# A change to a kernel

A Trainium2 kernel in Tile. Each change is traced through the code before it is run; then its result is given, and at the end why.

## The inputs

From the reference program:

~~~python
D_MODEL = 1024
BATCH = 1
SEQ = 1024
DEPTH = 2
GRID_W = 64
CTX_LEN = 256
D_MIX = D_MODEL
CONV_WIDTH = D_MIX // 4
CONV_KERNEL = 31
ATTN_WIDTH = D_MIX // 2
ATTN_HEAD_DIM = 64
ATTN_HEADS = ATTN_WIDTH // ATTN_HEAD_DIM
ATTN_KV_HEADS = 2
ATTN_GROUP = ATTN_HEADS // ATTN_KV_HEADS
ATTN_WINDOW = 128
ATTN_BLOCK = 128
ROPE_THETA = 10000.0
GLA_WIDTH = D_MIX - CONV_WIDTH - ATTN_WIDTH
GLA_HEADS = 4
GLA_DV = GLA_WIDTH // GLA_HEADS
GLA_DK = GLA_DV // 2
GLA_LOW_RANK = 16
GLA_TAU = 16.0
GLA_CHUNK = 64
NORM_EPS = 1e-6
NEG_INF = -1e30
F32 = jnp.float32
IN_COLUMNS = (
    ('a_val', CONV_WIDTH), ('a_glu', CONV_WIDTH), ('a_gate', CONV_WIDTH),
    ('b_q', ATTN_WIDTH), ('b_k', ATTN_KV_HEADS * ATTN_HEAD_DIM), ('b_v', ATTN_KV_HEADS * ATTN_HEAD_DIM), ('b_gate', ATTN_WIDTH),
    ('c_q', GLA_HEADS * GLA_DK), ('c_k', GLA_HEADS * GLA_DK), ('c_v', GLA_WIDTH),
    ('c_lr_f', GLA_LOW_RANK), ('c_lr_b', GLA_LOW_RANK), ('c_gate', GLA_WIDTH),
)
CHUNK = 64
def setup_inputs(seed=0):
    out = dict(first_inputs(seed))
    for name, value in second_inputs(seed + 1).items():
        if name != "x":
            out[name + "_2"] = value
    return out
def setup_inputs(seed=0):
    import zlib
    import numpy as np
    out = dict(_drawn_inputs(seed))
    spreads = {}
    factors = {'norm1_g_2': 4.268,
     'a_vnorm_g_2': 24.273,
     'a_bs_2': 7.157,
     'b_scale_2': 5.646,
     'c_norm_g_2': 8.0,
     'norm2_g_2': 5.067,
     'conv_b_2': 8.0}
    for name, (base, spread) in spreads.items():
        noise = np.random.default_rng([zlib.crc32(name.encode()), seed]).standard_normal(out[name].shape)
        drawn = base * np.exp(spread * noise) if base else spread * noise
        out[name] = jnp.asarray(drawn.astype(out[name].dtype))
    for name, factor in factors.items():
        out[name] = (out[name] * factor).astype(out[name].dtype)
    return out
~~~

## The kernel

This version passes the check below. Parts that the changes do not touch are left out, as marked.

~~~python
from contextlib import ExitStack, contextmanager
from itertools import chain
import numpy as np
import concourse.bass as bass
import concourse.tile as tile
from concourse import mybir
F32 = mybir.dt.float32
F32R = mybir.dt.float32r
U8 = mybir.dt.uint8
AF = mybir.ActivationFunctionType
ALU = mybir.AluOpType
AX = mybir.AxisListType
PSUM = bass.MemoryType.PSUM
DRAM = bass.MemoryType.DRAM
D = 1024
S = 1024
NC = 256
T = NC + S
# ... lines 19 to 58 left out
def run(steps):
    for _ in steps:
# ... lines 61 to 72 left out
def f(ap):
    return ap.bitcast(F32)
class Net:
    def __init__(self, tc, I, out, dbg=None):
        self.tc, self.nc, self.I, self.out = tc, tc.nc, I, out
# ... lines 78 to 82 left out
    def pool(self, name, bufs=1, **kw):
        return self.es.enter_context(self.tc.tile_pool(name=name, bufs=bufs, **kw))
    def setup(self):
# ... lines 86 to 93 left out
        self.psC = self.pool("psC", 3, space=PSUM)
        self.banks = [(self.psA, "mm")]
        self.all_banks = [(self.psC, "sc"), (self.psA, "mm"), (self.psB, "ax"), (self.psC, "sc"), (self.psA, "mm"),
                          (self.psB, "ax"), (self.psC, "sc"), (self.psA, "mm")]
# ... lines 98 to 108 left out
        for l in range(2):
# ... lines 110 to 112 left out
            self.lw.append(lw)
# ... lines 114 to 118 left out
        nc.sync.dma_start(out=self.sink, in_=self.I["sink"].broadcast_to([128, 16]))
# ... lines 120 to 132 left out
        self.ks_d = d.tile([2, 2, 2, 32, T], F32, name="ks_d")
        self.gg_d = d.tile([10, 128, 256], F32, name="gg_d")
        self.vs_d = d.tile([128, 10, 128], F32, name="vs_d")
# ... lines 136 to 138 left out
    def right(self, name, bufs=1):
        return self.tc.tile_pool(name=name, bufs=bufs, side="right", reuse_waits="tile")
    def in_order(self):
        return self.tc.manual_schedule(engines={self.nc.tensor.engine})
# ... lines 143 to 152 left out
    def rsqrt(self, out, x, inv):
        nc = self.nc
        nc.vector.tensor_scalar(out, x, inv, EPS, op0=ALU.mult, op1=ALU.add)
# ... lines 156 to 170 left out
    def load_w(self, src, n, pool=None):
# ... lines 172 to 175 left out
        for o in range(0, n, 512):
            c = slice(o, min(o + 512, n))
# ... lines 178 to 194 left out
    def gemm_seq(self, items, lag, nk=8, first=()):
        late = []
        for i, (src, acts, evac) in enumerate(items):
            w = first[i] if i < len(first) else self.load_w(src.rearrange("p k c -> p (k c)"), nk * 128)
            self.products(w, acts[:1], evac, nk)
            late.append((w, acts[1:], evac, nk))
# ... lines 201 to 209 left out
    def products(self, w, acts, evac, nk):
        hi, lo = w
        for key, a, n in acts:
            ps = self.bank(self.banks)
            for k in range(nk):
                c = slice(k * 128, k * 128 + 128)
# ... lines 216 to 225 left out
    def gemm_tm(self, name, src, n, toks, evac, between={}):
# ... lines 227 to 229 left out
        for grp in [toks[:n1]] + [[t] for t in toks[n1:n2]] + [toks[n2:]]:
            ps = [self.psA.tile([128, 512], F32, name="mm", tag="mm") for t in grp]
            for k in range(8):
                wh, wl = ws[k // 2]
                c = slice((k % 2) * n, (k % 2) * n + n)
# ... lines 235 to 242 left out
    def sums(self, st, acc, n):
        for j in range(n // 128):
            self.nc.tensor.matmul(st[:, j:j + 1], acc[:, j * 128:j * 128 + 128], self.ones[:, 0:1], start=True, stop=True)
    def spread(self, r, n):
# ... lines 247 to 251 left out
        for j in range(n // 128):
            nc.tensor.transpose(bc[:, j * 128:j * 128 + 128], r[:, j:j + 1].broadcast_to([128, 128]), self.ident)
# ... lines 254 to 256 left out
    def rstd(self, acc, n, inv):
        st = self.psB.tile([128, 512], F32, name="ax", tag="ax")
        self.sums(st, acc, n)
        rs = self.sm.tile([128, 8], F32, name="rs")
        self.rsqrt(rs[:, :n // 128], st[:, :n // 128], inv)
# ... lines 262 to 270 left out
    def apply_norm(self, x, bc, n, g, shift, pool):
        nc = self.nc
        t = self.nm.tile([128, 512], F32, name="nt", bufs=2)
        nc.vector.scalar_tensor_tensor(t[:, :n], x, g, bc, op0=ALU.mult, op1=ALU.mult)
# ... lines 275 to 283 left out
    def silu2(self, out, x, tanh_tmp):
        nc = self.nc
        nc.scalar.activation(tanh_tmp, x, AF.Tanh, scale=0.5)
        nc.vector.scalar_tensor_tensor(out, tanh_tmp, 1.0, x, op0=ALU.add, op1=ALU.mult)
# ... lines 288 to 297 left out
    def mods(self, blocks, bufs=4, MG=4):
        nc = self.nc
        pool, tag = (self.psC, "sc") if blocks[0] == (0, 2) else (self.psB, "ax")
        with self.right(f"wm{blocks[0][0]}{blocks[0][1]}", bufs) as wm:
            for o in range(0, len(blocks), MG):
# ... lines 303 to 315 left out
                for g, (l, j) in enumerate(grp):
                    c = slice(4 * j, 4 * j + 4)
                    mc = self.mc[l]
                    nc.vector.tensor_tensor(
                        mc[:, :, c], pt[:, :, 32 * g:32 * g + 2].rearrange("p i t -> p t i"),
                        self.col("b_mod", l * 24 + 4 * j, 4).unsqueeze(1).broadcast_to([128, 2, 4]), op=ALU.add)
                    if j in (2, 3):
                        nc.vector.tensor_scalar_add(mc[:, :, c], mc[:, :, c], 1.0)
    def layer1(self, l, mc, H, Hc, first=()):
        nc, tc, I = self.nc, self.tc, self.I
        last = l == 1
        lat = [(0, H[0], 512), (1, H[1], 512)]
        both = lat + [(2, Hc, 256)]
        al = lat if last else both
        W = I["w_fm1"][l]
        rng = {0: (NC, 512), 1: (NC + 512, 512), 2: (0, 256)}
        def toks(ctx):
            out = []
            if ctx:
                for j in range(2):
                    out.append((j, lambda k, j=j: (Hc[k][0][:, j * 128:j * 128 + 128], Hc[k][1][:, j * 128:j * 128 + 128])))
            for j in range(8):
                out.append((2 + j, lambda k, j=j: tuple(a[:, (j % 4) * 128:(j % 4) * 128 + 128] for a in H[j // 4][k])))
            return out
        with ExitStack() as es:
            go = es.enter_context(self.right(f"go{l}"))
            with self.right(f"cv{l}") as cp:
                conv, taps = self.conv_in(l, W, al, cp, first)
                self.pace = 1
                self.qk(l, W, both, al, rng)
                with self.right(f"pj{l}", 2) as pj, self.norm_scratch(f"c{l}"), self.right(f"cl{l}") as cl:
                    self.side, self.pace = chain(taps, self.conv_out(l, conv, cl)), 2
                    C = self.gla_proj(l, W, both, al, toks, rng, go, pj)
# ... lines 349 to 363 left out
            with tc.tile_pool(name=f"g2{l}", bufs=1, reuse_waits="tile") as g2, \
                    tc.tile_pool(name=f"g3{l}", bufs=2, reuse_waits="tile") as g3, \
                    tc.tile_pool(name=f"at1{l}", bufs=1, reuse_waits="tile") as a1:
                keys = self.gla_tail(l, C, g2, g3, lambda: self.attention_in(a1))
                self.attention(l, *keys)
    def conv_in(self, l, W, al, one, first):
# ... lines 370 to 379 left out
        with self.right(f"cth{l}", 6) as cp:
            for c in range(2):
                th = {}
                def ev_glu(key, ps, n, th=th):
                    th[key] = cp.tile([128, 512], F32, name="gth")
                    nc.scalar.activation(th[key][:, :n], ps, AF.Tanh, scale=0.5)
                def ev_val(key, ps, n, c=c, th=th):
                    u = U[(0 if key < 2 else 2), c]
                    o = 15 + (key * 512 if key < 2 else 0)
                    nc.vector.scalar_tensor_tensor(u[:, o:o + n], th[key][:, :n], 1.0, ps, op0=ALU.add, op1=ALU.mult)
                items += [(W[2 + c], al, ev_glu), (W[c], al, ev_val)]
            if l == 0:
                self.banks = [(self.psA, "mm"), (self.psC, "sc")]
            conv = groups, U
            taps = self.conv_taps(l, conv, one)
            self.ticks, self.side, self.pace = [None] * TB[l], taps, 3
            self.gemm_seq(items, LAG if l else LAG0, first=first)
            self.banks = [(self.psA, "mm")]
        return conv, taps
    def conv_taps(self, l, conv, one):
        nc = self.nc
        groups, U = conv
        wh = one.tile([128, 2, 31], F32, name="wh")
        o, _ = COLS["conv_w"]
        nc.vector.tensor_scalar_mul(
            wh, self.cols[:, o + 62 * l:o + 62 * l + 62].rearrange("p (c j) -> p c j", c=2), 0.5)
        self.A = {}
        for key, n in groups:
            for c in range(2):
                a = one.tile([128, n], F32, name=f"ca{key}{c}")
                u = U[key, c]
                self.not_before(nc.vector.tensor_scalar(a, u[:, 0:n], wh[:, c, 0:1], self.col("conv_b", 2 * l + c),
                                                        op0=ALU.mult, op1=ALU.add))
                for j in range(1, 31):
                    self.not_before(nc.vector.scalar_tensor_tensor(a, u[:, j:j + n], wh[:, c, j:j + 1], a,
                                                                   op0=ALU.mult, op1=ALU.add))
                    if n == S or j % 2 == 0:
                        yield
                self.A[key, c] = a
    def conv_out(self, l, conv, cp):
        nc = self.nc
        groups, A = conv[0], self.A
        lw, om = self.lw[l], self.om
        def part(key, h0, w):
            mu = self.psB.tile([128, 512], F32, name="ax", tag="ax")
            for c in range(2):
                self.not_before(nc.tensor.matmul(mu[:, :w], om, A[key, c][:, h0:h0 + w], start=c == 0, stop=c == 1))
            acc = cp.tile([128, 512], F32, name="cacc", bufs=1)
            for c in range(2):
                a = A[key, c][:, h0:h0 + w]
                nc.vector.tensor_sub(a, a, mu[:, :w])
                self.sq_acc(acc, a, w, c)
            yield
            r = self.rstd(acc, w, 1.0 / 256)
            yield
            bc = self.spread(r, w)
            for c in range(2):
                a = A[key, c][:, h0:h0 + w]
                nc.vector.tensor_mul(a, a, bc)
                t = cp.tile([128, 512], F32, name="ct", bufs=1)
                nc.gpsimd.tensor_scalar(a, a, lw[:, c:c + 1], lw[:, 2 + c:3 + c], op0=ALU.mult, op1=ALU.add)
                nc.scalar.activation(t[:, :w], a, AF.Tanh)
                nc.vector.scalar_tensor_tensor(a, t[:, :w], 1.0, a, op0=ALU.add, op1=ALU.mult)
                dst = self.y_d[c, :, h0:h0 + w] if key < 2 else self.yc_d[c]
                nc.sync.dma_start(out=dst, in_=a)
            yield
        for key, n in groups:
            for h0 in range(0, n, 512):
                yield from part(key, h0, min(512, n))
    def gla_proj(self, l, W, both, al, toks, rng, gp, gt):
        nc, I = self.nc, self.I
        last = l == 1
        cv = gp.tile([128, 10, 256], F32, name="cv")
        q = gp.tile([128, T], F32, name="gq")
        k = gp.tile([128, T], F32, name="gk")
        lr = gp.tile([128, 10, 32], F32, name="lr")
        def ev_v(j, ps):
            vt = gt.tile([128, 128], F32, name="vt")
            nc.scalar.copy(vt, ps[:, 0:128])
            nc.sync.dma_start(out=self.vs_d[:, j, :], in_=vt)
            nc.scalar.copy(cv[:, j, :], ps[:, 128:384])
        def ev_q(key, ps, n):
            o, _ = rng[key]
            nc.scalar.mul(q[:, o:o + n], ps, 32.0 ** -0.5)
        def ev_k(key, ps, n):
            o, _ = rng[key]
            nc.scalar.copy(k[:, o:o + n], ps)
        nw = gt.tile([128, 256], F32, name="gnw", bufs=1)
        nc.sync.dma_start(out=nw, in_=I["gla_norm"][l:l + 1].broadcast_to([128, 256]))
        def ev_g(j, ps):
            nc.vector.tensor_copy(lr[:, j, :], ps[:, 256:288])
            if not last or j >= 2:
                g = gt.tile([128, 256], F32, name="ggt")
                self.silu2(g, ps[:, 0:256], g)
                nc.gpsimd.tensor_mul(g, g, nw)
                nc.sync.dma_start(out=self.gg_d[j], in_=g)
        self.gemm_tm("tm2", I["w_tm2"][l], 288, toks(True), ev_g)
        self.pace = 3
        self.gemm_fm(W[12], both, ev_k)
        self.gemm_fm(W[11], al, ev_q)
        self.gemm_tm("tm1", I["w_tm1"][l], 384, toks(True), ev_v)
        return cv, q, k, lr
    def gla_prep(self, l, C, es, between):
        gp = es.enter_context(self.right(f"gp{l}"))
        with self.right(f"gt{l}", 4) as gt:
            self.gla_prep_(l, C, gp, gt, between)
    def gla_prep_(self, l, C, gp, gt, between):
        nc, tc, I = self.nc, self.tc, self.I
        cv, q, k, lr = C
        last = l == 1
        mk = gp.tile([128, 2, 128], U8, name="gmk")
# ... lines 491 to 498 stand in the diff
        scm = gt.tile([128, T], mybir.dt.bfloat16, name="scanm", bufs=1)
        nc.gpsimd.memset(scm, 1.0)
        nc.gpsimd.memset(ch(scm)[:, :, 0:1], 0.0)
        Vz = [gt.tile([128, 4, 2, 64], F32, name="Vz", bufs=2) for i in range(2)]
        for t in Vz:
            nc.gpsimd.memset(t, 0.0)
        LA = [gt.tile([128, T], F32, name="la", tag="g5") for d in range(2)]
        B = [gt.tile([128, T], F32, name="gb", tag="g5") for d in range(2)]
        for o, n in [(0, 256), (256, 512), (768, 512)]:
            pt = self.psC.tile([128, 512], F32, name="sc", tag="sc")
            for j in range(n // 128):
                nc.tensor.transpose(pt[:32, j * 128:j * 128 + 128], lr[:, o // 128 + j, :], self.ident)
            lt = gt.tile([32, 512], F32, name="lrT", bufs=1)
            nc.scalar.copy(lt[:, :n], pt[:32, :n])
            for d in range(2):
                ps = self.psC.tile([128, 512], F32, name="sc", tag="sc")
                nc.tensor.matmul(ps[:, :n], wu[:, d, :], lt[:, :n], start=True, stop=True)
                bu = self.col("b_up", 2 * l + d)
                nc.scalar.activation(B[d][:, o:o + n], ps[:, :n], AF.Abs, bias=bu)
                nc.vector.tensor_scalar(LA[d][:, o:o + n], ps[:, :n], bu, 0.0, op0=ALU.add, op1=ALU.min)
        for d in range(2):
            nc.scalar.activation(B[d], B[d], AF.Exp, scale=-1.0)
        for d in range(2):
            nc.scalar.activation(B[d], B[d], AF.Ln, bias=1.0)
        DEC = []
        for d in range(2):
            kst, b = LA[d], B[d]
            nc.vector.tensor_sub(kst, kst, b)
            if d == 0:
                nc.vector.tensor_tensor_scan(b, scm, kst, 0.0, op0=ALU.mult, op1=ALU.add)
                bl = ch(b)[:, :, 63:64]
            else:
                nc.vector.tensor_tensor_scan(b[:, ::-1], scm, kst[:, ::-1], 0.0, op0=ALU.mult, op1=ALU.add)
                bl = ch(b)[:, :, 0:1]
            dec = gp.tile([128, 20, 1], F32, name=f"dec{d}")
            nc.scalar.activation(dec, bl, AF.Exp, scale=1.0 / 16)
            nc.vector.tensor_tensor(ch(kst), bl.broadcast_to([128, 20, 64]), ch(b), op=ALU.subtract)
            nc.scalar.activation(kst, kst, AF.Exp, scale=1.0 / 16)
            nc.gpsimd.tensor_mul(kst, kst, k)
            DEC.append(dec)
        between(range(GS))
        SS = [gp.tile([128, 20, 64], F32, name=f"S{d}") for d in range(2)]
        orders = [list(range(20)), [3, 2, 1, 0] + list(range(19, 3, -1))]
        for tt in range(10):
            vz = Vz[tt % 2]
            for c2 in range(2):
                r = slice(64 * c2, 64 * c2 + 64)
                nc.vector.tensor_copy(vz[r, :, c2, :], cv[r, tt, :].rearrange("p (h d) -> p h d", h=4))
            pt = self.psC.tile([128, 512], F32, name="sc", tag="sc")
            for d in range(2):
                nc.tensor.transpose(pt[:, d * 128:d * 128 + 128], LA[d][:, tt * 128:tt * 128 + 128], self.ident)
            kt = gt.tile([128, 2, 128], F32, name="kt", bufs=2)
            nc.scalar.copy(kt, pt[:, :256].rearrange("p (d f) -> p d f", d=2))
            st = self.psB.tile([128, 2, 2, 64], F32, name="ax", tag="ax")
            with self.in_order():
                for d in range(2):
                    for h in range(4):
                        r = slice(32 * h, 32 * h + 32)
                        nc.tensor.matmul(st[r, d].rearrange("p c d -> p (c d)"), kt[:, d, r],
                                         vz[:, h].rearrange("p c d -> p (c d)"), start=True, stop=True)
            for d in range(2):
                nx = [orders[d][x + 1] if x < 19 else None for x in (orders[d].index(2 * tt), orders[d].index(2 * tt + 1))]
                if None not in nx and nx[1] == nx[0] + 1:
                    nc.scalar.copy(SS[d][:, nx[0]:nx[0] + 2, :], st[:, d])
                else:
                    for c2 in range(2):
                        if nx[c2] is not None:
                            nc.scalar.copy(SS[d][:, nx[c2], :], st[:, d, c2])
        for x in range(1, 19):
            for d in range(2):
                c, nx = orders[d][x], orders[d][x + 1]
                nc.vector.scalar_tensor_tensor(SS[d][:, nx, :], SS[d][:, c, :], DEC[d][:, c, :], SS[d][:, nx, :],
                                               op0=ALU.mult, op1=ALU.add)
        between(range(GS, 6))
        QI, KI = [], []
        for d in range(2):
            b = B[d]
            o0 = NC if last else 0
            eq = gp.tile([128, T], F32, name="qi") if d == 0 else gt.tile([128, T], F32, name="eq", tag="g5")
            nc.scalar.activation(eq[:, o0:], b[:, o0:], AF.Exp, scale=1.0 / 16)
            qi = eq if d == 0 else q
            nc.vector.tensor_mul(qi[:, o0:], eq[:, o0:], q[:, o0:])
            ek = gp.tile([128, T], F32, name="ki") if d == 0 else gt.tile([128, T], F32, name="ek", tag="g5")
            nc.scalar.activation(ek, b, AF.Exp, scale=-1.0 / 16)
            ki = ek if d == 0 else k
# ... lines 584 to 604 stand in the diff
                        if c == first[d]:
# ... lines 606 to 612 stand in the diff
                for o_, a_, b_, first_, last_ in group:
                    nc.tensor.matmul(o_, a_, b_, start=first_, stop=last_)
            sq = g3.tile([128, 4, 64], F32, name="gsq", bufs=1)
            ms = self.sm.tile([128, 4], F32, name="gms")
            nc.scalar.activation(sq, po, AF.Square)
            nc.vector.reduce_sum(ms, sq, axis=AX.X)
            self.rsqrt(ms, ms, 1.0 / 64)
            g4 = g.rearrange("p (h d) -> p h d", h=4)
            nc.vector.tensor_mul(g4, g4, po)
            nc.gpsimd.tensor_tensor(g4, g4, ms.unsqueeze(2).broadcast_to([128, 4, 64]), op=ALU.mult)
            return g
        def put(tt, pair):
            ps = self.psA.tile([128, 2, 2, 128], F32, name="mm", tag="mm")
            for j in range(2):
                for pr in range(2):
                    nc.tensor.transpose(ps[:, pr, j, :], pair[j][:, pr * 128:pr * 128 + 128], self.ident)
            yo = g3.tile([128, 2, 256], F32, name="gyo")
            nc.scalar.mul(yo, ps.rearrange("p r j t -> p r (j t)"), 0.5)
            dst = self.yc_d[6:8] if tt == 1 else self.y_d[6:8, :, (tt - 3) * 128:(tt - 1) * 128]
            nc.sync.dma_start(out=dst.rearrange("r p t -> p r t"), in_=yo)
        t0 = 2 if last else 0
        st = {}
        for tt in range(t0, 10 + LAG):
            if tt >= t0 + LAG:
                done.append(out(tt - LAG, *st.pop(tt - LAG)))
                if len(done) == 3:
                    put(tt - LAG - 1, done[:2])
                    del done[:2]
            if tt == t0 + AT:
                nxt = loads()
            if tt < 10:
# ... lines 644 to 663 stand in the diff
        for h in range(4):
            self.nc.sync.dma_start(out=dst[h], in_=x[32 * h:32 * h + 32])
    def qk(self, l, W, both, al, rng):
        nc, tc, I = self.nc, self.tc, self.I
        with self.right(f"qk{l}", 2) as qp, self.right(f"qk1{l}") as q1:
            rope = q1.tile([128, 2, S], F32, name="rope")
            nc.sync.dma_start(out=rope, in_=I["rope1"])
            def ev_k(key, ps, n):
                o, _ = rng[key]
                if key < 2:
                    t0 = slice(key * 512, key * 512 + 512)
                    r = qp.tile([128, 512], F32, name="qra", tag="qr", bufs=4)
                    t = qp.tile([128, 512], F32, name="qt", tag="qr", bufs=4)
                    nc.vector.tensor_mul(r, ps, rope[:, 0, t0])
                    nc.vector.scalar_tensor_tensor(t[0:64], ps[64:128], -1.0, rope[0:64, 1, t0], op0=ALU.mult, op1=ALU.mult)
                    nc.vector.tensor_mul(t[64:128], ps[0:64], rope[64:128, 1, t0])
                    nc.vector.tensor_add(r, r, t)
                    src = r
                else:
                    src = ps
                hi = qp.tile([128, 512], F32R, name="qhi")
                lo = qp.tile([128, 512], F32R, name="qlo")
                nc.scalar.copy(hi[:, :n], src[:, :n])
                nc.vector.tensor_sub(lo[:, :n], src[:, :n], f(hi[:, :n]))
                for i, t in enumerate((hi, lo)):
                    for a in range(2):
                        for v in range(2):
                            p = 64 * a + 32 * v
                            nc.sync.dma_start(out=self.ks_d[i, v, a, :, o:o + n], in_=f(t[p:p + 32, :n]))
            self.gemm_fm(W[10], both, ev_k)
            for g in range(2):
                st = {}
                def put(key, ab, src, n, g=g):
                    hi = qp.tile([128, 512], F32R, name="qhi")
                    lo = qp.tile([128, 512], F32R, name="qlo")
                    nc.scalar.copy(hi[:, :n], src)
                    self.split_lo(lo[:, :n], src, hi[:, :n])
                    d = self.qs_d if key < 2 else self.qsc_d
                    o = key * 512 if key < 2 else 0
                    for i, t in enumerate((hi, lo)):
                        self.store_heads(d[g, :, i, ab, :, o:o + n], f(t[:, :n]))
                def ev_a(key, ps, n):
                    s = qp.tile([128, 512], F32, name="qa")
                    nc.scalar.copy(s[:, :n], ps)
                    st[key] = s
                def ev_b(key, ps, n):
                    a = st[key][:, :n]
                    if key == 2:
                        put(key, 0, a, n)
                        b = qp.tile([128, 512], F32, name="qra", tag="qr", bufs=4)
                        nc.scalar.copy(b[:, :n], ps)
                        put(key, 1, b[:, :n], n)
                        return
                    t0 = slice(key * 512, key * 512 + 512)
                    cs, sn = rope[:, 0, t0], rope[:, 1, t0]
                    ra = qp.tile([128, 512], F32, name="qra", tag="qr", bufs=4)
                    rb = qp.tile([128, 512], F32, name="qrb", tag="qr", bufs=4)
                    t = qp.tile([128, 512], F32, name="qt", tag="qr", bufs=4)
                    nc.vector.tensor_mul(t, ps, sn)
                    nc.vector.tensor_mul(ra, a, cs)
                    nc.vector.tensor_sub(ra, ra, t)
                    put(key, 0, ra, n)
                    nc.vector.tensor_mul(rb, ps, cs)
                    nc.vector.tensor_mul(a, a, sn)
                    nc.vector.tensor_add(rb, rb, a)
                    put(key, 1, rb, n)
                self.pace = 2
                self.gemm_fm(W[6 + 2 * g], al, ev_a)
                self.pace = 1
                self.gemm_fm(W[7 + 2 * g], al, ev_b)
    def attention_in(self, a1):
        nc, I = self.nc, self.I
        mask = a1.tile([128, 3, 128], F32, name="mask")
        nc.sync.dma_start(out=mask, in_=I["mask"])
        kh = []
        for v in range(2):
            row = []
            for i in range(2):
                t = a1.tile([128, T], F32R, name=f"ks{v}{i}")
                for u in range(2):
                    nc.sync.dma_start(out=f(t[64 * u:64 * u + 64, :]), in_=self.ks_d[i, v])
                row.append(t)
            kh.append(row)
        vst = a1.tile([128, 10, 128], F32, name="vst")
        nc.sync.dma_start(out=vst, in_=self.vs_d)
        return mask.rearrange("p a b -> p (a b)"), kh, vst
    def attention(self, l, maskr, kh, vst):
        nc, tc, I = self.nc, self.tc, self.I
        with tc.tile_pool(name=f"at{l}", bufs=2, reuse_waits="tile") as ap:
            blocks = [("c", 0), ("c", 1)] if l == 0 else []
            blocks += [("l", i) for i in range(8)]
            late = []
            for kind, i in blocks:
                if kind == "l":
                    qd, yd = self.qs_d, self.y_d
                    lo_t, hi_t = max(0, i - 1), min(7, i + 1)
                    nl = hi_t - lo_t + 1
                else:
                    qd, yd = self.qsc_d, self.yc_d
                    lo_t, nl = 0, 0
                nkt = 2 + nl
                for v in range(2):
                    qt = ap.tile([128, 4, 128], F32R, name="qt", bufs=QB)
                    nc.sync.dma_start(
                        out=f(qt), in_=qd[v, :, :, :, :, i * 128:i * 128 + 128].rearrange("h a b f t -> (a b f) h t"))
                    n = nkt * 128
                    hs = slice(8 * l + 4 * v, 8 * l + 4 * v + 4)
                    P = ap.tile([128, 4, 641], F32, name="P", bufs=PBF)
                    mx = self.sm.tile([128, 2, 4], F32, name="mx")
                    sums = self.sm.tile([128, 4], F32, name="sums")
                    nc.gpsimd.tensor_copy(P[:, :, n], self.sink8[:, hs])
                    for pr in range(2):
                        pc = self.psC.tile([128, 512], F32, name="sc", tag="sc")
                        with self.in_order():
                            for hh in range(2):
                                for z in range(2):
                                    nc.tensor.matmul(pc[:, hh * 256:hh * 256 + 256], qt[:, 2 * pr + hh, :], kh[v][z][:, 0:256],
                                                     start=z == 0, stop=z == 1)
                        for hh in range(2):
                            h = 2 * pr + hh
                            nc.vector.tensor_tensor_reduce(
                                P[:, h, 0:256], pc[:, hh * 256:hh * 256 + 256], self.zero.broadcast_to([128, 256]), scale=1.0,
                                scalar=self.sink8[:, hs.start + h:hs.start + h + 1], op0=ALU.add, op1=ALU.max,
                                accum_out=mx[:, 0, h:h + 1])
                            if nl:
                                p = self.psC.tile([128, 512], F32, name="sc", tag="sc")
# ... lines 790 to 803 left out
                    for h in range(4):
                        if NV[h] == "A":
# ... lines 806 to 808 left out
                        eng.tensor_scalar(P[:, h, :n], P[:, h, :n], rs[:, h:h + 1], 1.0, op0=ALU.mult, op1=ALU.mult)
                    late.append(lambda v=v, i=i, P=P, nkt=nkt, lo_t=lo_t, yd=yd: self.attend(ap, vst, v, i, P, nkt, lo_t, yd))
# ... lines 811 to 814 left out
    def attend(self, ap, vst, v, i, P, nkt, lo_t, yd):
        nc = self.nc
        PT = []
        for kt in range(nkt):
# ... lines 819 to 826 left out
            PT.append(t)
        half = [slice(64 * u, 64 * u + 64) for u in range(2)]
        po = self.psA.tile([128, 512], F32, name="mm", tag="mm")
        with self.in_order():
            for kt in range(nkt):
                vt = kt if kt < 2 else 2 + lo_t + kt - 2
                for u in range(2):
                    nc.tensor.matmul(po[half[u], :256], vst[:, vt, 64 * v:64 * v + 64], PT[kt][:, u * 256:u * 256 + 256],
                                     start=kt == 0, stop=kt == nkt - 1)
        ot = ap.tile([128, 2, 128], F32, name="ot", bufs=2)
        nc.scalar.copy(ot, po[:, :256].rearrange("p (m t) -> p m t", m=2))
        nc.sync.dma_start(out=yd[2 + 2 * v:4 + 2 * v, :, i * 128:i * 128 + 128].rearrange("m p t -> p m t"), in_=ot)
    def out_proj(self, wsrc, gate, gate_c, finish, finish_c, gated, xin, xout, xc_in, l, g2=None):
        nc = self.nc
        with ExitStack() as es:
# ... lines 842 to 850 left out
            def load_y(key, n):
                Y = []
                for k in range(8):
                    src, gsrc = (self.y_d, self.bg_d) if key < 2 else (self.yc_d, self.bgc_d)
                    tk = slice(key * 512, key * 512 + 512) if key < 2 else slice(0, 256)
                    y = yp.tile([128, 512], F32, name="yl")
                    nc.sync.dma_start(out=y[:, :n], in_=src[k, :, tk])
                    if gated and k < 6:
                        g = yp.tile([128, 512], F32, name="gl")
                        nc.sync.dma_start(out=g[:, :n], in_=gsrc[k, :, tk])
                        nc.vector.scalar_tensor_tensor(y[:, :n], y[:, :n], 0.5, g[:, :n], op0=ALU.mult, op1=ALU.mult)
# ... lines 862 to 865 left out
                    Y.append((hi, lo))
                return Y
            def product(key, n, m, w, Y, acc, X):
                xr = yp.tile([128, 512], F32, name="xr")
                src = xin if key < 2 else xc_in
                tk = slice(key * 512, key * 512 + 512) if key < 2 else slice(0, 256)
                nc.sync.dma_start(out=xr[:, :n], in_=src[m, :, tk])
# ... lines 873 to 876 left out
                for k in range(8):
                    c = slice(k * 128, k * 128 + 128)
# ... lines 879 to 882 left out
                else:
                    gc = gate if key < 2 else gate_c
                    nc.vector.scalar_tensor_tensor(xn[:, :n], ps[:, :n], gc[:, m:m + 1], xr[:, :n], op0=ALU.mult, op1=ALU.add)
                if key < 2 and xout is not None:
                    nc.sync.dma_start(out=xout[m, :, tk], in_=xn[:, :n])
# ... lines 888 to 893 left out
                X.append(xn[:, :n])
# ... lines 895 to 932 left out
    def norm_mod(self, out, X, acc, n, mc, t, pool):
        bc = self.rstd_bc(acc, n, 1.0 / D)
        yield
        for k in range(8):
            out.append(self.apply_norm(X[k], bc, n, mc[:, t, 8 + k:9 + k], mc[:, t, k:k + 1], pool))
            yield
    def layer2(self, l, H):
        nc, tc, I = self.nc, self.tc, self.I
# ... lines 941 to 965 left out
        nc, I = self.nc, self.I
# ... lines 967 to 974 left out
    def spatial(self, l, zs, sp):
        nc, I = self.nc, self.I
        z, ss = zs
        vg = sp.tile([128, 256], F32, name="vg")
        nc.sync.dma_start(out=vg, in_=I["vnorm"][l:l + 1].broadcast_to([128, 256]))
# ... lines 980 to 983 left out
        for j in range(8):
            nc.vector.scalar_tensor_tensor(z[:, j, 256:], z[:, j, 256:], ss[:, j:j + 1], vg, op0=ALU.mult, op1=ALU.mult)
        for h in range(4):
# ... lines 987 to 990 left out
            nc.vector.scalar_tensor_tensor(u, ps.rearrange("p (j d) -> p j d", j=8), self.col("a_bs", 4 * l + h), u,
                                           op0=ALU.add, op1=ALU.mult)
# ... lines 993 to 1000 left out
    def pooling_in(self, l, W, lat, mp):
        nc = self.nc
        X = []
        for c in range(2):
# ... lines 1005 to 1009 left out
            X.append(xb)
        return X
    def pooling(self, l, X, mp):
        nc, I = self.nc, self.I
# ... lines 1014 to 1016 left out
        r, r0, r1 = slice(Z, Z + S), slice(Z, 2 * Z), slice(2 * Z, Z + S)
        sh = lambda t, d: t[:, Z - d:Z + S - d]
        for c, xb in enumerate(X):
# ... lines 1020 to 1029 left out
            for a, t in ((0, s1), (64, s2)):
                p = slice(a, a + 64)
                nc.vector.tensor_mul(t[p, r0], t[p, r0], cnt[p, c, :])
                nc.vector.tensor_sub(xb[p, r0], t[p, r0], xb[p, r0])
                nc.vector.scalar_tensor_tensor(xb[p, r1], t[p, r1], cnt[p, c, Z - 1:Z], xb[p, r1],
                                               op0=ALU.mult, op1=ALU.subtract)
    def pooling_out(self, l, X, mp):
        nc, I = self.nc, self.I
# ... lines 1038 to 1047 left out
    def rotate(self, W, lat, qp, q1):
        nc, I = self.nc, self.I
# ... lines 1050 to 1052 left out
        for which, dst in ((2, self.rq_d), (6, self.rk_d)):
            for g in range(2):
# ... lines 1055 to 1058 left out
                def ev_b(key, ps, n, g=g, dst=dst, sv=sv):
                    a = sv[key]
                    t0 = slice(key * 512, key * 512 + 512)
# ... lines 1062 to 1071 left out
                    for ab, x in ((0, ra), (1, rb)):
                        self.store_heads(dst[4 * g:4 * g + 4, ab, :, t0], x)
                items += [(W[which + 2 * g], lat, ev_a), (W[which + 2 * g + 1], lat, ev_b)]
        self.gemm_seq(items, LAG)
    def retention(self, l, V, rp, r1):
        nc, I = self.nc, self.I
# ... lines 1078 to 1084 left out
        st = None
        def load(j):
            tk = slice(j * 128, j * 128 + 128)
            q = rp.tile([128, 4, 128], F32, name="rq")
            k = rp.tile([128, 4, 128], F32, name="rk")
            for t, d in ((q, self.rq_d), (k, self.rk_d)):
                nc.sync.dma_start(
                    out=t, in_=d[:, :, :, tk].rearrange("(m h) a f t -> (h a f) m t", h=2))
            return q, k
        halves = [(g, slice(64 * g, 64 * g + 64)) for g in range(2)]
        nxt = load(0)
        for j in range(8):
            q, k = nxt
            ps = [self.psC.tile([128, 512], F32, name="sc", tag="sc") for g in range(2)]
            with self.in_order():
# ... lines 1100 to 1102 left out
            A = []
            for g in range(2):
                a = rp.tile([128, 4, 128], F32, name="ra", bufs=3)
                nc.vector.tensor_mul(a, ps[g].rearrange("p (h t) -> p h t", h=4), dm[:, g::2, :])
                A.append(a)
            if j < 7:
                pk = self.psC.tile([128, 512], F32, name="sc", tag="sc")
# ... lines 1110 to 1112 left out
                nc.vector.tensor_tensor(kd, pk.rearrange("p (h d) -> p h d", h=8),
                                        dec[:, 0, :].unsqueeze(2).broadcast_to([128, 8, 64]), op=ALU.mult)
# ... lines 1115 to 1117 left out
            if j:
                pc = [self.psC.tile([128, 4, 64], F32, name="sc", tag="sc") for g in range(2)]
                with self.in_order():
                    for m in range(4):
                        for g, r in halves:
                            nc.tensor.matmul(pc[g][:, m, :], q[r, m, :], st[r, m, :], start=True, stop=True)
                for g in range(2):
                    nc.vector.tensor_tensor(y[:, g::2, :], pc[g], dec[:, 1, g::2].unsqueeze(2).broadcast_to([128, 4, 64]),
                                            op=ALU.mult)
            if j < 7:
                pv = self.psB.tile([128, 512], F32, name="ax", tag="ax")
                for h in range(8):
                    hv = slice(h * 64, h * 64 + 64)
                    r = slice(64 * (h % 2), 64 * (h % 2) + 64)
                    nc.tensor.matmul(pv[r, (h // 2) * 64:(h // 2) * 64 + 64], kd[:, h, :], V[:, j, hv], start=True, stop=True)
            pi = self.psB.tile([128, 512], F32, name="ax", tag="ax")
            for h in range(8):
                hv = slice(h * 64, h * 64 + 64)
                nc.tensor.matmul(pi[:, hv], A[h % 2][:, h // 2, :], V[:, j, hv], start=True, stop=True)
            if j < 7:
# ... lines 1138 to 1141 left out
                else:
                    nc.gpsimd.tensor_tensor(ns, st, gam.unsqueeze(2).broadcast_to([128, 4, 64]), op=ALU.mult)
                    nc.vector.tensor_add(ns, ns, pvv)
                st = ns
# ... lines 1146 to 1152 left out
            nc.gpsimd.tensor_scalar(mu, mu, 1.0 / 64, 1.0, op0=ALU.mult, op1=ALU.mult)
            yv = V[:, j, :].rearrange("p (h d) -> p h d", h=8)
            nc.gpsimd.tensor_tensor(yv, y, mu.unsqueeze(2).broadcast_to([128, 8, 64]), op=ALU.subtract)
# ... lines 1156 to 1160 left out
    def retention_out(self, l, Y, toks, rp, r1, between):
        nc, I, ss = self.nc, self.I, self.rss
        ng = r1.tile([128, 512], F32, name="ng")
        nc.sync.dma_start(out=ng, in_=I["c_norm"][l:l + 1].broadcast_to([128, 512]))
        for j in range(8):
            y = Y[:, j, :]
            y3 = y.rearrange("p (h d) -> p h d", h=8)
            nc.vector.tensor_tensor(y3, y3, ss[:, j, :].unsqueeze(2).broadcast_to([128, 8, 64]), op=ALU.mult)
            nc.vector.tensor_mul(y, y, ng)
        late = []
        def ev_g(j, ps):
# ... lines 1172 to 1176 left out
            late.append((j, g))
# ... lines 1178 to 1193 left out
    def ffn_in(self, l, B):
        nc = self.nc
        X0 = []
        def fin(key, X, acc):
# ... lines 1198 to 1201 left out
            def scaled(ks):
                for k in ks:
                    nc.vector.scalar_tensor_tensor(X[k], X[k], self.col("norm2", 8 * l + k), bc, op0=ALU.mult, op1=ALU.mult)
            yield
            if key == 0:
                for o, name in ((0, "11"), (4, "21")):
                    B[name] = []
                    for k in range(o, o + 4):
                        scaled([k])
                        B[name].append(self.split(self.hp[0], X[k]))
# ... lines 1212 to 1222 left out
            for k in range(4, 8):
                scaled([k])
                B["22"].append(self.split(pools["22"], X[k]))
# ... lines 1226 to 1234 left out
    def ffn(self, l, B, xd, finish):
        nc, tc, I = self.nc, self.tc, self.I
        NJ = 22
        self.lo_pool = LP_FFN
        with self.right(f"fw{l}", 2) as fw, self.right(f"fe{l}", 2) as fe, self.right(f"ft{l}", 2) as ft:
# ... lines 1240 to 1245 left out
            def parts(q, names):
                hi = self.wt.tile([128, 1024], F32R, name="whi")
                lo = self.wt.tile([128, 1024], F32R, name="wlo")
                for i, (name, x) in enumerate(names):
                    c = slice(512 * i, 512 * i + 512)
# ... lines 1251 to 1267 left out
            def conv(q, side, x):
# ... lines 1269 to 1275 left out
                for o in (1, 2):
                    nc.vector.scalar_tensor_tensor(t[:, o:], x[:, 0:S - o], wc(2 - o), t[:, o:], op0=ALU.mult, op1=ALU.add)
# ... lines 1278 to 1284 left out
            def mul(*ab):
                ps = self.bank(self.all_banks)
                for i, ((hi, lo), b) in enumerate(ab):
                    for k in range(4):
                        c = slice(k * 128, k * 128 + 128)
                        self.mm3(ps, hi[:, c], lo[:, c], B[b][k][0], B[b][k][1], i == 0 and k == 0, i == len(ab) - 1 and k == 3)
# ... lines 1291 to 1321 left out
            for q in range(HEAD):
# ... lines 1323 to 1325 left out
                first.append((ps, (a11, a12), (a21, a22)))
            for q, ((p1, p2, p3, p4), r1, r2) in enumerate(first):
                side = []
                for i, (a, b, (w1, w2)) in enumerate(((p1, p2, r1), (p3, p4, r2))):
# ... lines 1330 to 1333 left out
                    side.append((y, e, mul((w1, "T1"), (w2, "22"))))
# ... lines 1335 to 1400 left out
    def run(self):
        nc, tc, I = self.nc, self.tc, self.I
# ... lines 1403 to 1408 left out
        with self.norm_scratch("x0"), self.right("x0") as xp:
            X, B = {}, {}
            def load(key, n):
# ... lines 1412 to 1414 left out
                for k in range(8):
# ... lines 1416 to 1418 left out
                    X[key].append(x)
# ... lines 1420 to 1432 left out
            def operands(key, n):
                t = 0 if key < 2 else 1
                H[key] = []
                for k, x in enumerate(X[key]):
                    hi = self.hp[key].tile([128, n], F32R, name="hi", tag="h")
                    lo = self.hp[key].tile([128, n], F32R, name="lo", tag="h")
                    sc, sh = mc[:, t, 8 + k:9 + k], mc[:, t, k:k + 1]
                    nc.scalar.activation(hi, x, AF.Identity, scale=sc, bias=sh)
                    nc.gpsimd.tensor_scalar(x, x, sc, sh, op0=ALU.mult, op1=ALU.add)
                    nc.vector.tensor_sub(lo, x, f(hi))
                    H[key].append((hi, lo))
# ... lines 1444 to 1471 left out
        def fin1(key, X, acc, acc2):
            st = self.psB.tile([128, 512], F32, name="ax", tag="ax")
            self.sums(st, acc, 512)
            self.sums(st[:, 4:], acc2, 512)
            r1 = self.sm.tile([128, 4], F32, name="r1")
            r2 = self.sm.tile([128, 4], F32, name="r2")
            self.rsqrt(r1, st[:, 0:4], 1.0 / D)
            nc.vector.tensor_mul(r2, r1, r1)
            nc.vector.tensor_mul(r2, r2, st[:, 4:8])
# ... lines 1481 to 1485 left out
            for k in range(8):
                H2[key].append(self.apply_norm(X[k], bc, 512, gg[:, k:k + 1], None, self.hp[key]))
                yield
            bc = self.spread(r1, 512)
            for k in range(8):
                yield
                nc.vector.scalar_tensor_tensor(X[k], X[k], self.col("final_norm", k), bc, op0=ALU.mult, op1=ALU.mult)
# ... lines 1493 to 1495 left out
        for l in range(2):
# ... lines 1497 to 1502 left out
            def fin3(key, X, acc, l=l, H2=H2):
                bc = self.rstd_bc(acc, 512, 1.0 / D)
                H2[key] = []
                for k in range(8):
                    yield
                    if l == 0:
                        H2[key].append(self.apply_norm(X[k], bc, 512, self.col("norm1", 8 + k), None, self.hp[key]))
                    else:
                        nc.vector.scalar_tensor_tensor(X[k], X[k], self.col("final_g", k), bc, op0=ALU.mult, op1=ALU.mult)
# ... lines 1512 to 1516 left out
def pack(inp):
# ... lines 1518 to 1531 left out
    ab = lambda t, h: t.reshape(2, 1024, -1, h, 2, 32).transpose(0, 1, 2, 4, 3, 5).reshape(2, 1024, -1)
    out["w_fm1"] = fm(np.concatenate([a_val, a_glu, a_gate, ab(b_q, 4), ab(b_k, 2), c_q, c_k, b_gate], axis=-1))
# ... lines 1534 to 1538 left out
    out["w_fm2"] = fm(np.concatenate([xb, ab(q, 4), ab(k, 4)], axis=-1))
# ... lines 1540 to 1578 left out
    same = (s_ // 64) == (t_ // 64)
    out["gla_mask"] = np.stack([same & (s_ <= t_), same & (s_ >= t_)], axis=1).astype(f32)
    out["gla_heads"] = (np.arange(128)[:, None] // 32 == np.arange(4)).astype(f32)
# ... lines 1582 to 1611 left out
~~~

## The check

Each version is built for the chip and then run in the instruction-level simulator with its race detector on. The run must end, and the outputs must be finite and agree with the reference within bounds. A version can fail by a data race, a semaphore race, a deadlock, NaN or inf, wrong values, a read of memory that it has not written, or a refusal by the build. The simulator fills memory that was never written with NaN and refuses most reads of bytes that still belong to an earlier tile. Tile gives a tile its slot at its first write; tiles of one tag take their slots in the order in which the code first writes them, while other ready work may be reordered; a deadlock over slots is found when the kernel is built.

## Change 1, to the kernel above

~~~diff
--- before.py
+++ after.py
@@ -491,8 +491,6 @@
         mkf = gt.tile([128, 2, 128], F32, name="mkf", bufs=1)
         nc.sync.dma_start(out=mkf, in_=I["gla_mask"])
         nc.vector.tensor_copy(mk, mkf)
-        hm = gp.tile([128, 4], F32, name="hm")
-        nc.sync.dma_start(out=hm, in_=I["gla_heads"])
         wu = gt.tile([32, 2, 128], F32, name="wu", bufs=1)
         nc.sync.dma_start(out=wu, in_=I["w_gup"][l])
         ch = lambda t: t.rearrange("p (c t) -> p c t", t=64)
@@ -584,21 +582,22 @@
             nc.gpsimd.tensor_mul(ki, ek, k)
             QI.append(qi)
             KI.append(ki)
-        self.G = QI, KI, SS, mk, hm
+        self.G = QI, KI, SS, mk
     def gla_tail(self, l, C, g2, g3, loads):
         nc, tc, I = self.nc, self.tc, self.I
         cv, last = C[0], l == 1
-        QI, KI, SS, mk, hm = self.G
+        QI, KI, SS, mk = self.G
         Az = [[g2.tile([128, 4, 128], F32, name=f"Az{d}{i}") for i in range(2)] for d in range(2)]
         for t in Az[0] + Az[1]:
             nc.gpsimd.memset(t, 0.0)
         first = [0, 3]
         done = []
-        def out(tt, A, Q, g):
+        def out(tt, A, g):
             po = self.psB.tile([128, 4, 64], F32, name="ax", tag="ax")
             group = []
             for h in range(4):
                 steps, rows = [], [None]
+                r = slice(32 * h, 32 * h + 32)
                 steps.append((po[:, h], A[:, h, :], cv[:, tt, h * 64:h * 64 + 64]))
                 for d in range(2):
                     for c in (2 * tt, 2 * tt + 1):
@@ -606,7 +605,7 @@
                             continue
                         o = 64 * (c % 2)
                         rows.append(o)
-                        steps.append((po[o:o + 64, h], Q[d][:, h, o:o + 64], SS[d][:, c, :]))
+                        steps.append((po[o:o + 64, h], QI[d][r, c * 64:c * 64 + 64], SS[d][r, c, :]))
                 ends = {max(i for i, x in enumerate(rows) if x == o) for o in (0, 64)}
                 group += [(*s_, i == 0, i in ends) for i, s_ in enumerate(steps)]
             with self.in_order():
@@ -644,20 +643,19 @@
                 g = g3.tile([128, 256], F32, name="ggt", bufs=GB)
                 nc.sync.dma_start(out=g, in_=self.gg_d[tt])
                 tk = slice(tt * 128, tt * 128 + 128)
-                A, Q = [], []
+                A = []
+                pa = [self.psC.tile([128, 4, 128], F32, name="sc", tag="sc") for d in range(2)]
+                with self.in_order():
+                    for h, d in ((0, 0), (1, 1), (2, 0), (3, 1), (1, 0), (0, 1), (3, 0), (2, 1)):
+                        r = slice(32 * h, 32 * h + 32)
+                        nc.tensor.matmul(pa[d][:, h, :], KI[d][r, tk], QI[d][r, tk], start=True, stop=True)
                 for d in range(2):
-                    qz = g3.tile([128, 4, 128], F32, name="qz", bufs=6)
-                    nc.gpsimd.tensor_tensor(qz, QI[d][:, tk].unsqueeze(1).broadcast_to([128, 4, 128]),
-                                            hm.unsqueeze(2).broadcast_to([128, 4, 128]), op=ALU.mult)
-                    pa = self.psC.tile([128, 4, 128], F32, name="sc", tag="sc")
-                    nc.tensor.matmul(pa, KI[d][:, tk], qz, start=True, stop=True)
                     a = Az[d][tt % 2]
-                    nc.vector.copy_predicated(a, mk[:, d:d + 1, :].broadcast_to([128, 4, 128]), pa)
+                    nc.vector.copy_predicated(a, mk[:, d:d + 1, :].broadcast_to([128, 4, 128]), pa[d])
                     A.append(a)
-                    Q.append(qz)
                 both = g3.tile([128, 4, 128], F32, name="Ab")
                 nc.vector.tensor_add(both, *A)
-                st[tt] = both, Q, g
+                st[tt] = both, g
         put(9, done)
         return nxt
     def store_heads(self, dst, x):
~~~

### Trace

1. The hunks in order.
- Hunk 1 removes the SBUF tile `hm` (pool `gp`, [128, 4]) and its sync DMA from `I["gla_heads"]`.
- Hunk 2 drops `hm` from `self.G`, drops `Q` from the signature of `out`, and adds `r = slice(32 * h, 32 * h + 32)` in the head loop.
- Hunk 3 changes the state matmuls into `po` (psB, tag "ax", one bank, [128, 4, 64]): the stationary operand becomes `QI[d][r, c * 64:c * 64 + 64]`, [32, 64], and the moving operand `SS[d][r, c, :]`, [32, 64]. K goes from 128 to 32.
- Hunk 4 removes `qz` and its GpSimd product. Two tiles `pa[0]`, `pa[1]` (psC, tag "sc", 3 slots, [128, 4, 128] fp32, one bank each) take eight K = 32 matmuls under `in_order`. `st[tt]` holds `both, g`.

2. Names. `hm` was read only by the removed `qz` product. `self.G` packs four values and unpacks four. `out(tt - LAG, *st.pop(tt - LAG))` passes `both, g` to `A, g`. These agree.

3. Values of the scores. Before, `qz[:, h, :]` was `QI[d][:, tk]` zeroed outside partitions 32h..32h+31, since `gla_heads` is `np.arange(128)[:, None] // 32 == np.arange(4)`. The contraction with `KI[d][:, tk]` over 128 partitions therefore equals the contraction over `r`. The new `matmul(pa[d][:, h, :], KI[d][r, tk], QI[d][r, tk])` forms that sum: M = 128, N = 128. All eight (h, d) pairs appear once, so both tiles are written in full before `copy_predicated`.

4. Values of the state term. Old columns: `Q[d][:, h, o:o + 64]` is token tt·128 + o. New: c·64. For tt = 0, c = 1: 64 and 64. For tt = 5, c = 10, 11: 640, 704 on both sides. For tt = 9, c = 19: 1152 + 64 = 1216 = 19·64, ending at 1280 = T. The arithmetic is unchanged.

5. Are the new reads written? For l = 1, `QI` is written from `o0 = NC` = 256, and `t0 = 2` gives `tk` from 256 and c from 4, column 256. `SS[d][:, c]` is unwritten only for `orders[d][0]`, 0 and 3, which `if c == first[d]: continue` skips. `QI` is now read LAG trips later, in `out`; `QI[0]` lives in `gp` and `QI[1]` is `q` from `go`, and `out` already read `SS` from `gp` and `cv` from `go` at that point. `gp` is entered on `es`, and the call that passes `es` lies in left-out lines.

6. Operand legality. Both operands of each new matmul start at partition 32h = 0, 32, 64, 96 and agree with one another. The Trainium skill, "TensorE: Matmul & The Clock Gate", allows tile positions at those four rows, taken from the operands' start partitions, and states that matmuls in distinct row groups run concurrently, starting about 4 ns apart while starting and ending in program order. Outputs start at partition 0 or 64 and stay in one bank. All operands are fp32 in SBUF. The build has no illegal operand here.

7. Slots. Trip tt = 0 writes `pa[0]` first (pair (0, 0)), then `pa[1]` (pair (1, 1)): two of three "sc" slots. Trip 1 puts `pa[0]` in the third slot; its `pa[1]` waits for a release, which follows the `copy_predicated` of trip 0. That copy needs only trip 0's eight matmuls and `Az[d][0]`, both earlier in code order. No cycle forms. The waits removed with `qz` include `QI` and `hm` to GpSimd and GpSimd to TensorE; Tile now orders TensorE after the writers of `QI` directly.

8. Zero regions in `pa`. Every matmul has `start=True, stop=True` and its own 128 columns. Each start clears the bank's bits, not its data, and nothing accumulates afterwards. Earlier heads' columns survive.

9. Do two row tiles write one bank of `pa` together? Sequence as (row, bank): (0, b0), (32, b1), (64, b0), (96, b1), (32, b0), (0, b1), (96, b0), (64, b1). Neighbours differ in bank, but matmuls 1 and 3 use rows 0 and 64, both into b0, on all four quadrants since M = 128. Matmul 2 between them sits in row 32, a third row group, so it runs alongside and does not hold matmul 3 until matmul 1 ends. The Trainium skill, "PSUM — Partial Sum Buffer", states that different row tiles cannot access one bank at the same time, that software must synchronise them, and that such writes into one bank × quadrant raise the collision error at four or more fp32 columns. Here each has 128 columns. Tile orders two TensorE writes by queue order only, and `in_order` is `manual_schedule(engines={self.nc.tensor.engine})`, which fixes issue order and adds no completion wait. Matmuls 2 and 4 collide the same way in b1. The alternation of banks does not close the suspicion: the conflict is present on the first trip.

10. The same question for `po`, tt = 5. Head 0: one K = 128 matmul with start, then four K = 32 matmuls in row 0, into partitions 0–63 and 64–127. Head 1: a K = 128 matmul, then four in row 32. Head h's columns are 64h..64h+63, all in the one bank. Row 0 and row 32 writes are separated only by the full-array matmul of the next head; the Trainium skill does not say that such a matmul drains the earlier row tile before the later one writes. This is a possible second conflict, reached LAG trips after step 9.

11. Accumulation flags in `po`. `rows`, `ends` and the start on step 0 are untouched. Head h's start clears the bank's bits on all four quadrants and sets them on its own columns; its state matmuls add there. Head h−1 has issued all its matmuls earlier, and matmuls complete in program order. The sums are right if nothing collides.

12. Space falls: `hm` and six `qz` slots of 2 KiB per partition go, and PSUM pools keep their sizes.

13. Weighing. Names, indices, written bytes, operand legality, slots and flags close. The fault met first is in the score block on the first trip of `gla_tail` for l = 0: four row tiles write two banks with no wait between writers of one bank, on every schedule, because `in_order` fixes that sequence. The possible conflict in `po` comes later. The expected result is a PSUM bank conflict between TensorE row tiles, reported as a data race.

Verdict before the run: it fails with a data race (chance of passing: 22 in 100).

### Result

The version failed with a data race.

~~~text
PsumBankConflict: PSUM bank conflict (core 0): PE WRITE(sc_3685) and the earlier PE WRITE(sc_3685) both use PSUM bank 6, partitions 0-31, and nothing orders them: the earlier instruction is PE instruction #1907 and engine PE is only synchronized with PE instructions through #1834. PSUM collision: two Tensor Engine matmuls from different row tiles (stationary operands at SBUF partitions 0 and 64, tiling mode 32x128) write the same PSUM bank quadrant (partitions 0-127 and 0-127) without ordering. The PE array runs different row tiles of one tiling mode concurrently; on trn2 this is NRT error 1004 (PSUM_COLLISION) at 4 or more fp32 columns per matmul and silently wrong sums at 1-2 columns.
Prior Instruction I-3689 :  PE Matmult wait:S[Pool_49]>=71 out=[dt.float32@sc_3685_set:[[512, 128], [1, 128]]] in=[dt.float32@qi_3650_set:[[1280, 32], [1, 128]], dt.float32@ki_3653_set:[[1280, 32], [1, 128]]] start_tensor_calc=True stop_tensor_calc=True tile_size=(32, 128) tile_position=(0, 0) 
Current Instruction I-3691 :  PE Matmult out=[dt.float32@sc_3685_set+256:[[512, 128], [1, 128]]] in=[dt.float32@qi_3650_set+81920:[[1280, 32], [1, 128]], dt.float32@ki_3653_set+81920:[[1280, 32], [1, 128]]] start_tensor_calc=True stop_tensor_calc=True tile_size=(32, 128) tile_position=(64, 0) 
~~~

## Trying a fix

Step 9 found this: rows 0 and 64 (I-3689, I-3691) both write `sc_3685`, bank 6, with PE synchronised only through #1834. Each row tile needs its own PSUM tile, so slot reuse supplies the wait. `po` mixes row tiles likewise (step 10) and gets the same cure.

~~~diff
--- before.py
+++ after.py
@@ -594,10 +594,12 @@
         done = []
         def out(tt, A, g):
-            po = self.psB.tile([128, 4, 64], F32, name="ax", tag="ax")
-            group = []
+            sq = g3.tile([128, 4, 64], F32, name="gsq", bufs=1)
+            ms = self.sm.tile([128, 4], F32, name="gms")
+            g4 = g.rearrange("p (h d) -> p h d", h=4)
             for h in range(4):
+                po = self.psB.tile([128, 64], F32, name="ax", tag="ax")
                 steps, rows = [], [None]
                 r = slice(32 * h, 32 * h + 32)
-                steps.append((po[:, h], A[:, h, :], cv[:, tt, h * 64:h * 64 + 64]))
+                steps.append((po[:, :], A[:, h, :], cv[:, tt, h * 64:h * 64 + 64]))
                 for d in range(2):
                     for c in (2 * tt, 2 * tt + 1):
@@ -606,17 +608,13 @@
                         o = 64 * (c % 2)
                         rows.append(o)
-                        steps.append((po[o:o + 64, h], QI[d][r, c * 64:c * 64 + 64], SS[d][r, c, :]))
+                        steps.append((po[o:o + 64, :], QI[d][r, c * 64:c * 64 + 64], SS[d][r, c, :]))
                 ends = {max(i for i, x in enumerate(rows) if x == o) for o in (0, 64)}
-                group += [(*s_, i == 0, i in ends) for i, s_ in enumerate(steps)]
-            with self.in_order():
-                for o_, a_, b_, first_, last_ in group:
-                    nc.tensor.matmul(o_, a_, b_, start=first_, stop=last_)
-            sq = g3.tile([128, 4, 64], F32, name="gsq", bufs=1)
-            ms = self.sm.tile([128, 4], F32, name="gms")
-            nc.scalar.activation(sq, po, AF.Square)
+                with self.in_order():
+                    for i, (o_, a_, b_) in enumerate(steps):
+                        nc.tensor.matmul(o_, a_, b_, start=i == 0, stop=i in ends)
+                nc.scalar.activation(sq[:, h, :], po, AF.Square)
+                nc.vector.tensor_mul(g4[:, h, :], g4[:, h, :], po)
             nc.vector.reduce_sum(ms, sq, axis=AX.X)
             self.rsqrt(ms, ms, 1.0 / 64)
-            g4 = g.rearrange("p (h d) -> p h d", h=4)
-            nc.vector.tensor_mul(g4, g4, po)
             nc.gpsimd.tensor_tensor(g4, g4, ms.unsqueeze(2).broadcast_to([128, 4, 64]), op=ALU.mult)
             return g
@@ -644,14 +642,12 @@
                 nc.sync.dma_start(out=g, in_=self.gg_d[tt])
                 tk = slice(tt * 128, tt * 128 + 128)
-                A = []
-                pa = [self.psC.tile([128, 4, 128], F32, name="sc", tag="sc") for d in range(2)]
-                with self.in_order():
-                    for h, d in ((0, 0), (1, 1), (2, 0), (3, 1), (1, 0), (0, 1), (3, 0), (2, 1)):
-                        r = slice(32 * h, 32 * h + 32)
-                        nc.tensor.matmul(pa[d][:, h, :], KI[d][r, tk], QI[d][r, tk], start=True, stop=True)
-                for d in range(2):
-                    a = Az[d][tt % 2]
-                    nc.vector.copy_predicated(a, mk[:, d:d + 1, :].broadcast_to([128, 4, 128]), pa[d])
-                    A.append(a)
+                A = [Az[d][tt % 2] for d in range(2)]
+                for h in range(4):
+                    r = slice(32 * h, 32 * h + 32)
+                    pa = self.psC.tile([128, 2, 128], F32, name="sc", tag="sc")
+                    for d in range(2):
+                        nc.tensor.matmul(pa[:, d, :], KI[d][r, tk], QI[d][r, tk], start=True, stop=True)
+                    for d in range(2):
+                        nc.vector.copy_predicated(A[d][:, h, :], mk[:, d, :], pa[:, d, :])
                 both = g3.tile([128, 4, 128], F32, name="Ab")
                 nc.vector.tensor_add(both, *A)
~~~

Each score tile now has one row tile; the fourth tile takes a slot only after both masked copies have read its predecessor, and those copies waited for TensorE. Each `po` likewise serves one head, read before its release. Slot waits point only backwards. Bank counts stay. The remaining risk is `po`, where a K = 128 matmul and K = 32 matmuls of another tiling mode share a bank unordered; the message names only one mode, so passing is likelier. Chance of passing: 80 in 100.

The patched version passed the check.

The run confirms that one PSUM tile per row tile removes the reported conflict with K = 32 and without `qz` and `hm`; the patched version was not run on a chip. It cures the fault in the score block. With three "sc" slots, the fourth head's scores wait for copies of an earlier head. The `po` hunk was not tested alone, so its need is not proven. Each `po` still takes K = 128 and K = 32 matmuls in queue order alone; the check reported nothing there.

## Why change 1 failed

The rule: TensorE writes from different row tiles of one tiling mode into one bank × quadrant need explicit ordering. The message and the page named in step 9 agree on it, and both give error 1004 at four or more fp32 columns, so by that rule a chip would raise the error. Before the change, `qz`, masked by `hm`, made one K = 128 matmul the single writer of each score bank.

The trace in hindsight. Step 9 decided it. One phrase of step 7 is false: the `copy_predicated` does not need only the matmuls and `Az[d][0]`, since it also reads `mk`; `mk` is written earlier, in `gla_prep_`, so the step's conclusion stands.

The first result bears out step 6 (the build accepted the operands) and shows that the build found no slot deadlock (step 7). The conflict of matmuls 2 and 4 in `pa[1]` and the possible conflict in `po` of step 10 were never run: the check stopped earlier, and the patched version splits both tiles by head. It keeps the operand slices of steps 3 and 4 and the start and stop flags of step 11, and its pass supports their values. It also reads `QI` in `out` as late as step 5 describes; that step rested on left-out lines for the call that passes `es`, and said so.

To carry over. When a change slices matmul operands to K = 32 at different start partitions, list (row tile, bank, quadrants) for every matmul and look for two row tiles writing one bank × quadrant without a completion wait. Alternating banks between neighbours or fixing issue order does not order them; with a PSUM tile for each row tile, slot reuse supplies the wait.
